# A change to a kernel

A Trainium2 kernel in raw Bass. Each change is traced through the code before it is run; then its result is given, and at the end why.

## The inputs

From the reference program:

~~~python
D_MODEL = 1024
BATCH = 1
SEQ = 256
DEPTH = 1
D_MIX = D_MODEL
D_A = D_MIX // 2
D_B = D_MIX - D_A
A_GROUPS = 8
A_GROUP_DIM = D_A // A_GROUPS
CHUNK = 128
B_HEADS = 8
HEAD_DIM = D_B // B_HEADS
DILATED_BRANCHES = ((128, 1), (512, 4), (2048, 16))
ROPE_THETA = 10000.0
D_IN = 2 * D_A + 3 * D_B
N_KEYS = 128
N_EXPERTS = N_KEYS * N_KEYS
PEER_HEADS = 8
PEER_TOPK = 16
D_KEY = 256
PEER_TOKEN_BLOCK = 128
EPS = 1e-6
DEPTH_2 = 2
CHUNK_2 = 64
QBLOCK = 128
HEAD_DIM_2 = 64
HEADS_A = 8
HEADS_B = 8
WIDTH_A = HEADS_A * HEAD_DIM_2
WIDTH_B = HEADS_B * HEAD_DIM_2
D_MIX_2 = WIDTH_A + WIDTH_B
IDX_HEADS = 8
IDX_DIM = 64
TOPK_MAX = 256
N_BUCKETS = 32
MAX_DISTANCE = 128
ALPHA = (2.0 * DEPTH_2) ** 0.25
DN_BETA = (8.0 * DEPTH_2) ** -0.25
LN_EPS = 1e-5
SPLIT_SIZES = (WIDTH_A, WIDTH_A, WIDTH_A, WIDTH_A,
               WIDTH_B, WIDTH_B, WIDTH_B, WIDTH_B,
               IDX_HEADS * IDX_DIM, IDX_DIM, IDX_HEADS)
N_IN = int(sum(SPLIT_SIZES))
def setup_inputs(seed=0):
    out = dict(first_inputs(seed))
    for name, value in second_inputs(seed + 1).items():
        if name != "x":
            out[name + "_2"] = value
    return out
def setup_inputs(seed=0):
    import zlib
    import numpy as np
    out = dict(_drawn_inputs(seed))
    spreads = {}
    factors = {'ln_v_g': 3.63,
     'ln_v_b': 3.498,
     'b_spatial': 3.227,
     'out_norm_a_g': 3.397,
     'out_norm_b_g': 3.49,
     'norm2_g': 3.085,
     'final_norm_g': 2.819,
     'rel_bias_2': 6.848}
    for name, (base, spread) in spreads.items():
        noise = np.random.default_rng([zlib.crc32(name.encode()), seed]).standard_normal(out[name].shape)
        drawn = base * np.exp(spread * noise) if base else spread * noise
        out[name] = __import__('jax').numpy.asarray(drawn.astype(out[name].dtype))
    for name, factor in factors.items():
        out[name] = (out[name] * factor).astype(out[name].dtype)
    return out
~~~

## The kernel

This version passes the check below. Parts that the changes do not touch are left out, as marked.

~~~python
import math
from contextlib import ExitStack
import numpy as np
import concourse.bass as bass
from concourse import mybir
F32 = mybir.dt.float32
F32R = mybir.dt.float32r
F16 = mybir.dt.float16
U32 = mybir.dt.uint32
ALU = mybir.AluOpType
ACT = mybir.ActivationFunctionType
AX = mybir.AxisListType
P = 128
T = 256
NB = T // P
D = 1024
KC = D // P
HD = 64
NH = 8
NK = 128
TOPK = 16
LAYERS = 2
EPS = 1e-6
LN_EPS = 1e-5
SCALE = HD ** -0.5
ALPHA = (2.0 * LAYERS) ** 0.25
BIG = 1e30
# ... lines 28 to 36 stand in the diff
GATE_PARTS = 2
GATE_SCALE = 2.0 ** 14
# ... lines 39 to 45 left out
def constants():
# ... lines 47 to 52 left out
    rows = lambda a: a.reshape(NB, P, -1).transpose(1, 0, 2).reshape(P, -1)
# ... lines 54 to 75 left out
    where, at = {}, 0
# ... lines 77 to 79 left out
    return where, np.concatenate([np.asarray(a, np.float32) for a in parts.values()], 1)
EARLY = 2 * NB * HD + NB * T + SPAN
U_IN = 0
U_OUT = U_IN + 20
U_QUERY = U_OUT + 8
U_PEER1 = U_QUERY + 16
U_AMID = U_PEER1 + U_AHEAD
U_DOWN = U_PEER1 + NK
U_LAYER = U_DOWN + NK
# ... lines 89 to 95 stand in the diff
def first_plan():
    before = {3: [("relative", 0)], 10: [("turned", 0)], 11: [("scores", 0)], 13: [("scores", 1), ("exps", 0)],
# ... lines 98 to 110 left out
LAYER_GROUPS = ["qI", "kI", "qA", "kA", "qB", "kB", "vB", "vA", "gA", "gB"]
def layer_plan():
    before = {6: [("turn_w", 0)], 7: [("index", 0), ("top", 0)], 9: [("index", 1)], 10: [("bias", 0)],
              14: [("stick_z", 0)], 15: [("stick_z", 1)], 16: [("top", 1), ("stick_exp", 0)], 17: [("stick_exp", 1)],
              18: [("stick_ln", 0)], 19: [("stick_ln", 1)],
              20: [("stick_sp", 0), ("stick_sp", 1)], 21: [("tail", 0)], 22: [("tail", 1)],
              23: [("tail_exp", 0), ("scores", 0)], 24: [("tail_exp", 1)], 25: [("exps", 0)],
              27: [("probs", 0), ("bias", 1)], 28: [("values", 0)], 29: [("scores", 1)],
# ... lines 119 to 121 left out
        for part in range(1 if name == "kI" else 4):
# ... lines 123 to 126 left out
def amid_after(quad):
    if quad == QUADS - 1:
        return AMID - 1
# ... lines 130 to 136 stand in the diff
    if g < G_QUERY:
        return U_OUT + 4 * (g - G_OUT + 1)
    if g < G_LAYER:
        return U_QUERY + 4 * (g - G_QUERY + 1)
    layer, j = divmod(g - G_LAYER, G_PER_LAYER)
# ... lines 142 to 148 stand in the diff
        sb = lambda name, shape, dt=F32: ctx.enter_context(nc.sbuf_tensor(name, shape, dt))
        psum = lambda name, shape: ctx.enter_context(nc.psum_tensor(name, shape, F32))
        sem = lambda name: ctx.enter_context(nc.semaphore(name))
        def home(first):
# ... lines 153 to 160 stand in the diff
        def const(name):
            first, n = where[name]
            return cst_early[:, first:first + n] if first < EARLY else cst[:, first - EARLY:first - EARLY + n]
        ident, iota, suffix, ones = const("ident"), const("iota"), const("suffix"), const("ones")
# ... lines 165 to 168 left out
        X = sb("X", [P, NB, D])
        home(192)
        XTh = sb("XTh", [P, KC, T], F32R)
        XTl = sb("XTl", [P, KC, T], F32R)
        gain = sb("gain", [P, 4, KC])
        RB = sb("RB", [P, T])
        GF = sb("GF", [KC, P])
# ... lines 176 to 178 left out
        ring = sb("ring", [P, SLOTS, UNIT])
        ringh = sb("ringh", [P, SLOTS, UNIT], F32R)
        ringl = sb("ringl", [P, SLOTS, UNIT], F32R)
# ... lines 182 to 184 left out
        lsum = sb("lsum", [P, NB, NH])
        rsum = sb("rsum", [P, NB, NH])
# ... lines 187 to 194 stand in the diff
        m8 = sb("m8", [P, 8])
        GP = sb("GP", [P, GATE_PARTS, T], F16)
        ln_eps = sb("ln_eps", [P, 1])
        at = [0]
        def place(n):
            v = flat[:, at[0]:at[0] + n]
            at[0] += n
            assert at[0] <= NK * T
            return v
        XN = place(2048).rearrange("p (b d) -> p b d", b=NB)
# ... lines 205 to 221 left out
        SM1 = place(2048).rearrange("p (h s) -> p h s", h=NH)
        assert at[0] <= 24576
# ... lines 224 to 230 stand in the diff
        CAND = WK.rearrange("p b n k -> p (b n k)").rearrange("p (b h k) -> p b h k", b=NB, h=NH)
        V16 = place(512).rearrange("p (b n k) -> p b n k", b=NB, n=2 * NH)
        IX = place(512).bitcast(U32).rearrange("p (b n k) -> p b n k", b=NB, n=2 * NH)
        IXF = place(512).rearrange("p (b n k) -> p b n k", b=NB, n=2 * NH)
        SC = place(256).rearrange("p (b h k) -> p b h k", b=NB, h=NH)
        CI = place(256).bitcast(U32).rearrange("p (b h k) -> p b h k", b=NB, h=NH)
# ... lines 237 to 242 stand in the diff
        KW, KD = place(256), PICKT[:, 2, :]
        TM = [place(1024).rearrange("p (b d) -> p b d", b=NB) for _ in range(4)]
        VAT, GAT, VBT, GBT = TM
# ... lines 246 to 255 left out
        XTF = XN.rearrange("p b d -> p (b d)").rearrange("p (c t) -> p c t", c=KC)
        W4 = psum("W4", [P, 4, 512])
        A4 = psum("A4", [P, 4, 512])
        IOTA, TG = A4[:, 0, 0:P], A4[:, 2:4, 0:T]
        CF = W4[:, 3, :].rearrange("p (a b h k) -> p a b h k", a=2, b=NB, h=NH)
        EQ = A4[:, :, :].rearrange("p b n -> p (b n)").rearrange("p (h k j) -> p h k j", h=NH, k=TOPK)
# ... lines 262 to 267 stand in the diff
        unit_used = sem("unit_used")
        rest_in = sem("rest_in")
# ... lines 270 to 273 left out
        dve_step, act_step = sem("dve_step"), sem("act_step")
        sq_done, sqrt_done, rows_ready = sem("sq_done"), sem("sqrt_done"), sem("rows_ready")
        tr_done, tr_act, tr_dve = sem("tr_done"), sem("tr_act"), sem("tr_dve")
# ... lines 277 to 281 left out
        gmax_ready, gexp_done, pick_ready, pickT_done, pickT_ready = (sem(n) for n in (
            "gmax_ready", "gexp_done", "pick_ready", "pickT_done", "pickT_ready"))
        u_gelu = sem("u_gelu")
# ... lines 285 to 292 stand in the diff
        rel_done, rel_out = sem("rel_done"), sem("rel_out")
        z_done, z_ready, z_ln, sp_ready, tail_done, tail_sub, stick_exp, stick_done = (sem(n) for n in (
# ... lines 295 to 301 left out
        hi_done, lo_done, tr_lo = sem("hi_done"), sem("lo_done"), sem("tr_lo")
# ... lines 303 to 306 left out
        hh_done, hl_done = sem("hh_done"), sem("hl_done")
# ... lines 308 to 310 left out
        def _(sp):
# ... lines 312 to 363 left out
        def _(pool):
# ... lines 365 to 369 left out
            def split_low(u):
                slot = u % SLOTS
                pool.wait_ge(hi_done, u + 1)
                pool.tensor_tensor(ringl[:, slot, :], ring[:, slot, :], ringh[:, slot, :].bitcast(F32), ALU.subtract)\
                    .then_inc(lo_done, 1)
            for u in range(U_PEER1):
                split_low(u)
                if u == 0:
                    pool.dma_start(cst_early, consts[:, 0:EARLY]).then_inc(small_in[0], 16)
                if u == SLOTS - 1:
                    pool.dma_start(LV, rows[:, 0:1024]).then_inc(small_in[2], 16)
                    pool.dma_start(bias_s[:], bsT).then_inc(small_in[3], 16)
                if u == 2 * SLOTS:
                    pool.dma_start(WST.rearrange("p g q -> p (g q)"), wsT).then_inc(wst_in, 16)
                    pool.dma_start(keysT.rearrange("p a k -> p (a k)"), skT).then_inc(wst_in, 16)
# ... lines 385 to 390 stand in the diff
                if u == 4 * SLOTS:
# ... lines 392 to 405 stand in the diff
            pool.wait_ge(lo_done, U_LAYER + SLOTS - 1)
            split_low(U_LAYER + SLOTS - 1)
            pool.wait_ge(skew_out, 16)
            pool.dma_start(BT, bass.AP(skewed.tensor, T - P - 1, [[TABLE, P], [SPAN, NH], [1, 3 * P]])).then_inc(bias_in, 16)
# ... lines 410 to 418 left out
        def _(pe):
# ... lines 420 to 424 left out
            def product(dst, stationary, moving, start, stop):
                passes = ((0, 0), (0, 1), (1, 0))
                for n, (a, b) in enumerate(passes):
                    last = pe.matmul(dst, stationary[a], moving[b], start=start and n == 0, stop=stop and n == 2,
                                     skip_group_check=True)
                return last
# ... lines 431 to 621 left out
                return last
# ... lines 623 to 634 stand in the diff
            def ahead(i, s):
                pe.wait_ge(lo_done, SLOTS * i + (U_PEER1 + s + 1))
                pe.wait_ge(u_gelu, SLOTS * i + (s + 1))
                up((U_PEER1 + s) % SLOTS, s)
# ... lines 639 to 641 left out
            pe.wait_ge(pick_ready, NB)
            for a in range(3):
# ... lines 644 to 649 stand in the diff
            for q in range(QUADS):
                if q < 2:
                    pe.wait_ge(u_gelu, SLOTS + U_AHEAD - 2 + q)
# ... lines 653 to 662 left out
                if j is not None:
                    if j == 0:
                        pe.wait_ge(u_gelu, SLOTS + U_AHEAD)
                    pe.wait_ge(lo_done, U_AMID + j + 1)
                    if j >= 2:
                        pe.wait_ge(amid_gelu, j - 1)
# ... lines 669 to 676 stand in the diff
            down((U_DOWN + 1) % SLOTS, 1)
            with pe.Fori(0, DOWN_TURNS) as i:
                for n in range(2, 8):
                    pe.wait_ge(lo_done, 6 * i + (U_DOWN + n + 1))
                    pe.wait_ge(hl_done, 6 * i + (n + 1))
                    down((U_DOWN + n) % SLOTS, n % 2)
            for n in range(6 * DOWN_TURNS + 2, NK):
                pe.wait_ge(lo_done, U_DOWN + n + 1)
                pe.wait_ge(hl_done, n + 1)
                down((U_DOWN + n) % SLOTS, n % 2, final=n == NK - 1)
                if n == TURN_AT:
# ... lines 688 to 695 stand in the diff
                if layer:
# ... lines 697 to 708 left out
                for step, arg in layer_plan():
                    r = NB * (layer + 1) + (arg if step in ("scores", "probs", "values") else 0)
                    keys = P * (arg + 1) if step in ("index", "scores") else 0
                    if step == "unit":
                        n, j, part = arg
# ... lines 714 to 723 left out
                        if LAYER_GROUPS[j] == "kI":
# ... lines 725 to 727 left out
                            for k in range(KC):
                                pe.matmul(A4[:, b0, 0:T], wh[:, k, :], XTh[:, k, :], start=k == 0, stop=False,
                                          skip_group_check=True)
# ... lines 731 to 859 left out
        def _(act):
            steps = [0]
            squares = [0]
            def step(ins):
                ins.then_inc(act_step, 1)
                steps[0] += 1
                act.wait_ge(act_step, steps[0])
# ... lines 867 to 968 left out
            act.dma_start(x_kept.rearrange("(b p) d -> p b d", p=P), X[:]).then_inc(x_saved, 16)
# ... lines 970 to 976 left out
            for tb in range(NB):
                act.wait_ge(keys_done, tb + 1)
                act.activation(SS[:, tb, 0:8, :].rearrange("p n k -> p (n k)"),
# ... lines 980 to 1007 stand in the diff
            def last_hots(quad):
# ... lines 1009 to 1012 left out
                act.wait_ge(hot_abs, (4 - HOTS_BY_VECTOR) * (quad + 1))
                hot = FIRST_HOT[:, quad % 2, HOTS_BY_VECTOR:4, :]
                act.activation(hot, hot, ACT.Relu, scale=-1.0, bias=1.0).then_inc(hot_act, 1)
            def copy_gates(quad):
                c = U_AHEAD + finished_before(quad)
                act.wait_ge(gate_dve, quad + 3)
                act.activation(H[:, c:NK, 4 * quad:4 * quad + 4],
                               W4[:, quad % 2, :].rearrange("p (t e) -> p e t", t=4)[:, c:NK, :],
                               ACT.Copy, scale=1.0 / GATE_SCALE).then_inc(gate_act, 1)
            act.nop().then_inc(gate_act, 2)
# ... lines 1023 to 1065 stand in the diff
                    act.wait_ge(unit_used, 6 * i + (U_DOWN + n + 1))
                    column_high(6 * i + (n + 2), n % 2)
                    next_high(6 * i + (U_DOWN + n + 1), 32 * i + 16 * (u // SLOTS + 1), u % SLOTS)
            step(act.activation(primer[:, 0:1], zeros[:, 0:1], ACT.Sqrt))
# ... lines 1070 to 1089 stand in the diff
                rms(tb, W4[:, 2 * tb:2 * tb + 2, :].rearrange("p a b -> p (a b)"), MIX[:, tb, :], D, 0)
            for layer in range(LAYERS):
# ... lines 1092 to 1096 left out
                for step_name, arg in layer_plan():
# ... lines 1098 to 1105 left out
                    elif step_name == "out":
# ... lines 1107 to 1120 left out
                        else:
                            for tb in range(NB):
                                scale = 1.0 if layer else stat[:, tb, 3:4]
# ... lines 1124 to 1169 left out
        def _(dve):
            steps = [0]
            roots = [0]
            def step(ins):
                ins.then_inc(dve_step, 1)
                steps[0] += 1
                dve.wait_ge(dve_step, steps[0])
# ... lines 1177 to 1286 left out
            for tb in range(NB):
# ... lines 1288 to 1297 left out
                dve.scalar_tensor_tensor(out=stat[:, tb, 1:2], in0=stat[:, tb, 4:5], scalar=1.0 / D, in1=stat[:, tb, 7:8],
                                         op0=ALU.mult, op1=ALU.add).then_inc(mean_in, 1)
                if tb:
                    dve.wait_ge(grp_free[G_OUT % 2], 2 * (G_OUT // 2 + 1))
                    dve.wait_ge(grp_free[(G_OUT + 1) % 2], 2 * ((G_OUT + 1) // 2 + 1))
                    dve.nop().then_inc(kept, NB)
# ... lines 1304 to 1309 stand in the diff
                dve.tensor_copy(QT[:, 4 * n + 2:4 * n + 4, :], A8[:, 4 * (g % 2) + 2:4 * (g % 2) + 4, :])\
                    .then_inc(grp_free[g % 2], 1)
            for tb in range(NB):
                dve.wait_ge(keys_done, tb + 1)
                dve.tensor_copy(SS[:, tb, 8:16, :].rearrange("p n k -> p (n k)"),
                                (W4, A4)[tb][:, 2:4, :].rearrange("p a b -> p (a b)")).then_inc(keys_dve, 1)
# ... lines 1316 to 1318 left out
            def top16(values, indices, src, work, n):
# ... lines 1320 to 1329 left out
                step(last)
# ... lines 1331 to 1337 stand in the diff
                pairs = V16[:, tb, :, :].rearrange("p (h a) k -> p h a k", a=2)
# ... lines 1339 to 1344 left out
                dve.tensor_tensor(PICK[:, 2, tb, :].rearrange("p (h k) -> p h k", h=NH), SC[:, tb, :, :],
                                  SC[:, tb, :, 0:1].broadcast_to([P, NH, TOPK]), ALU.subtract).then_inc(gmax_ready, 1)
# ... lines 1347 to 1350 left out
                for a in range(2):
                    step(dve.tensor_tensor(EQ, CF[:, a, tb, :, :].unsqueeze(3).broadcast_to([P, NH, TOPK, TOPK]),
                                           iota[:, 0:TOPK].unsqueeze(1).unsqueeze(1).broadcast_to([P, NH, TOPK, TOPK]),
# ... lines 1354 to 1373 stand in the diff
                first, s = 4 * quad, quad % 2
# ... lines 1375 to 1384 left out
            def apply_gates(quad):
                c = U_AHEAD + finished_before(quad)
                if c > U_AHEAD:
                    dve.wait_ge(col_done, c - U_AHEAD)
                h = H[:, 0:c, 4 * quad:4 * quad + 4]
# ... lines 1390 to 1398 stand in the diff
                    .then_inc(col_done, 1)
# ... lines 1400 to 1403 left out
            dve.wait_ge(u_gelu, SLOTS + U_AHEAD)
            for q in range(QUADS):
                dve.wait_ge(gate_done, q + 1)
# ... lines 1407 to 1422 stand in the diff
            column_low(0, 0)
            column_low(1, 1)
            finish_amid(AMID - 1)
# ... lines 1426 to 1442 stand in the diff
                    dve.wait_ge(tr_act, high_seen[0] + at + 1)
                    ins = dve.scalar_tensor_tensor(out=XTl[:, c, :], in0=XTF[:, c, :], scalar=gain[:, 3, c:c + 1],
                                                   in1=XTh[:, c, :].bitcast(F32), op0=ALU.mult, op1=ALU.subtract)
# ... lines 1446 to 1459 stand in the diff
            for tb in range(NB):
# ... lines 1461 to 1463 left out
            for tb in range(NB):
                dve.wait_ge(v_back, tb + 1)
                dve.scalar_tensor_tensor(out=X[:, tb, :], in0=W4[:, 2 * tb:2 * tb + 2, :].rearrange("p a b -> p (a b)"),
                                         scalar=stat[:, tb, 3:4], in1=FG, op0=ALU.mult, op1=ALU.mult).then_inc(x_back, 1)
            dve.wait_ge(x_back, NB)
            for layer in range(LAYERS):
# ... lines 1470 to 1581 left out
                def add_half(tb, half):
                    g = g0 + 10 + half
                    c = slice(half * 512, (half + 1) * 512)
                    dve.scalar_tensor_tensor(out=X[:, tb, c], in0=X[:, tb, c], scalar=ALPHA,
                                             in1=A4[:, 2 * (g % 2) + tb, :], op0=ALU.mult, op1=ALU.add,
                                             accum_out=stat[:, tb, 8 + half:9 + half]).then_inc(grp_free[g % 2], 1)
# ... lines 1588 to 1611 left out
def kernel(**inputs):
# ... lines 1613 to 1618 left out
    w2 = a["w_in_2"]
    starts = [4096, 0, 512, 2048, 2560, 3072, 1024, 1536, 3584]
    host = {
        "x": a["x"],
# ... lines 1623 to 1629 stand in the diff
        "w_in": _groups(a["w_in"][0], 5),
# ... lines 1631 to 1636 stand in the diff
                            for w in w2]),
        "w2_wi": _np.stack([w[:, 4672:4680].reshape(KC, P, NH).transpose(1, 0, 2) for w in w2], 1).reshape(P, -1),
        "w_out2": _np.stack([_groups(w, 2) for w in a["w_out_2"]]),
# ... lines 1640 to 1654 left out
~~~

## The check

Each version is built for the chip and then run in the instruction-level simulator with its race detector on. The run must end, and the outputs must be finite and agree with the reference within bounds. A version can fail by a data race, a semaphore race, a deadlock, NaN or inf, wrong values, a read of memory that it has not written, or a refusal by the build. The simulator fills memory that was never written with NaN and refuses most reads of bytes that still belong to an earlier tile.

## Change 1, to the kernel above

~~~diff
--- before.py
+++ after.py
@@ -28,9 +28,13 @@
 GONE = 3e38
 SLOTS = 3
 UNIT = 1024
-U_AHEAD = 66
-BEFORE_PICKS = U_AHEAD - 2 * SLOTS
-QUADS = T // 4
+TD = 224
+TS = T - TD
+HP_END = 2 * TD + TS
+U_AHEAD = 75
+BEFORE_PICKS = 39
+LOWS_BY_POOL = 42
+QUADS = TD // 4
 AMID = NK - U_AHEAD
 FIRST_AMID = 1
 DOWN_TURNS = 20
@@ -89,7 +93,15 @@
 UNITS_PER_LAYER = 9 * 4 + 1 + 8
 U_KI = [U_LAYER + layer * UNITS_PER_LAYER + 4 for layer in range(LAYERS)]
 TURN_AT = 6 * DOWN_TURNS + 2
+FOLD_AT = TURN_AT + 2
 FIRST_CHUNKS = [4, 5, 6, 7, 0, 1, 2, 3]
+FIRST_COLUMN = [7, 6, 0, 1, 3, 5, 2, 4]
+PICK_ORDER = (1, 0)
+GROUPS = P // TS
+GATHERS = NK // GROUPS
+GATHER_SLOTS = 3
+DOTS_AT_ONCE = 3
+DOTS_AHEAD = DOTS_AT_ONCE + (U_AHEAD - LOWS_BY_POOL) // 2
 G_OUT, G_QUERY, G_LAYER, G_PER_LAYER = 5, 7, 11, 12
 FIRST_GROUPS = ["q", "k", "v", "v_a", "u_a"]
 FIRST_COLUMNS = (2, 3, 4, 1, 0)
@@ -130,7 +142,21 @@
     j = quad - FIRST_AMID
     return j if 0 <= j < AMID - 1 else None
 def finished_before(quad):
-    return max(0, quad - FIRST_AMID - 1)
+    return min(max(0, quad - FIRST_AMID - 1), AMID - 1)
+def gated_before(j):
+    return TD if j == AMID - 1 else 4 * min(FIRST_AMID + j + 2, QUADS)
+def dot_after(quad):
+    k, r = divmod(quad - 2, 4)
+    return DOTS_AHEAD + k if r == 0 and k >= 0 and DOTS_AHEAD + k < GATHERS else None
+def gathered_after(n):
+    if n < 2:
+        return DOTS_AHEAD + n + 1
+    k, r = divmod(n - 6, 4)
+    g = DOTS_AHEAD + GATHER_SLOTS + k
+    return g if r == 0 and k >= 0 and g < GATHERS + GATHER_SLOTS else None
+def added_after(col):
+    k, r = divmod(col, 3)
+    return GATHERS + k if r == 2 and k < GATHERS else None
 def units_through(g):
     if g < G_OUT:
         return U_IN + 4 * (g + 1)
@@ -142,7 +168,7 @@
     return U_LAYER + layer * UNITS_PER_LAYER + (4 if j == 0 else 4 * j + 1)
 def seat(h):
     return (h % 2) * (NH // 2) + h // 2
-def program(nc, x, consts, cols, rows, wsT, bsT, skT, w_in, w_out, w_query, exp_u, exp_v, w2, w2_ki, w2_wi, w_out2,
+def program(nc, x, consts, cols, rows, wsT, bsT, skT, w_in, w_out, w_query, exp_u, exp_u_rows, exp_v, w2, w2_ki, w2_wi, w_out2,
             lng2, rel_bias, scratch, skewed, x_kept, out):
     where, _ = constants()
     with ExitStack() as ctx:
@@ -153,8 +179,8 @@
             n = (first - (nc.sbuf_base + 31) // 32 * 32) % 512
             if n:
                 sb(f"gap{nc.sbuf_base}", [P, n // 4])
-        H = sb("H", [P, NK, T])
-        flat = H[:, :, :].rearrange("p a b -> p (a b)")
+        flat = sb("H", [P, NK * T])
+        H = flat[:, 0:NK * TD].rearrange("p (a t) -> p a t", t=TD)
         n_const = sum(n for _, n in where.values())
         cst = sb("cst", [P, n_const - EARLY])
         cst_early = flat[:, 24576:24576 + EARLY]
@@ -187,8 +213,7 @@
         PICKT = sb("PICKT", [P, 3, T])
         gs = sb("gs", [P, NB, 2, NH])
         home(192)
-        Hh = sb("Hh", [P, 2, T], F32R)
-        Hl = sb("Hl", [P, 2, T], F32R)
+        HP = sb("HP", [P, 2, 512], F32R)
         WI = sb("WI", [P, NB, NH])
         zeros = sb("zeros", [P, P])
         primer = sb("primer", [P, 1])
@@ -224,7 +249,7 @@
         halves = X[:, :, :].rearrange("p b d -> p (b d)").bitcast(F16)
         FIRST_HOT = halves[:, 0:2 * 4 * P].rearrange("p (s n e) -> p s n e", s=2, n=4)
         GATED_HOT = halves[:, 2 * 4 * P:2 * 4 * P * (1 + GATE_PARTS)].rearrange("p (s n a e) -> p s n a e", s=2, n=4, a=GATE_PARTS)
-        at[0] = U_AHEAD * T
+        at[0] = 60 * TD
         QT = place(4096).rearrange("p (n t) -> p n t", n=2 * NH)
         SS = place(4096).rearrange("p (b n k) -> p b n k", b=NB, n=2 * NH)
         WK = place(4096).rearrange("p (b n k) -> p b n k", b=NB, n=2 * NH)
@@ -237,6 +262,15 @@
         CH = IX.rearrange("p b (a h) k -> p a b h k", a=2)
         PICK = place(768).rearrange("p (a b n) -> p a b n", a=3, b=NB)
         CWK = QT.rearrange("p n t -> p (n t)").rearrange("p (b h k) -> p b h k", b=NB, h=NH)
+        assert at[0] <= NK * TD
+        at[0] = NK * TD
+        GATHERED = [place(D) for _ in range(GATHER_SLOTS)]
+        XB = place(D)
+        ACC = XB
+        GAIN_ROW = GATHERED[0]
+        E = GATHERED[2].bitcast(U32)[:, 0:P]
+        IDX = RB[:, 0:32].bitcast(U32)
+        ZD, GQ, GA, SEL = (RB[:, 32 * n:32 * n + 32] for n in range(1, 5))
         at[0] = shared_end
         FT = [place(1024).rearrange("p (c t) -> p c t", c=4) for _ in range(5)]
         QIT, QAT, KAT, QBT, KBT = FT
@@ -262,6 +296,7 @@
         SECOND = A4[:, 0, 0:P].rearrange("p (h k) -> p h k", h=NH)
         W8 = W4[:, :, :].rearrange("p b (c t) -> p (b c) t", c=2)
         A8 = A4[:, :, :].rearrange("p b (c t) -> p (b c) t", c=2)
+        DOWN = [W4[:, 0, :], W4[:, 1, :], W4[:, 2, :], W4[:, 3, :], A4[:, 2, :], A4[:, 3, :], A4[:, 0, :], A4[:, 1, :]]
         const_in = sem("const_in")
         small_in = [sem(f"small_in{n}") for n in range(4)]
         slot_in = [sem(f"slot_in{n}") for n in range(SLOTS)]
@@ -285,8 +320,11 @@
         hot_ready, gate_done, gate_act, gate_dve = sem("hot_ready"), sem("gate_done"), sem("gate_act"), sem("gate_dve")
         hot_act, hot_abs = sem("hot_act"), sem("hot_abs")
         col_done = sem("col_done")
-        h_final, xt_done, xt_kept, v_done, v_back, end_gain = (sem(n) for n in (
-            "h_final", "xt_done", "xt_kept", "v_done", "v_back", "end_gain"))
+        h_final, xt_kept, v_done, v_back, end_gain = (sem(n) for n in ("h_final", "xt_kept", "v_done", "v_back", "end_gain"))
+        row_in, xb_set, xb_in, idx_set, idx_in, gq_in, zd_gelu = (sem(n) for n in (
+            "row_in", "xb_set", "xb_in", "idx_set", "idx_in", "gq_in", "zd_gelu"))
+        gath_in = [sem(f"gath_in{n}") for n in range(GATHER_SLOTS)]
+        gath_used = sem("gath_used")
         r1_ready, pair_done = sem("r1_ready"), sem("pair_done")
         r_ready, rb_done, rb_ready, x_back = sem("r_ready"), sem("rb_done"), sem("rb_ready"), sem("x_back")
         end_turned, end_kept = sem("end_turned"), sem("end_kept")
@@ -385,6 +423,11 @@
                     pool.dma_start(GF[:], bass.AP(rows.tensor, D, [[P, KC], [1, P]])).then_inc(end_gain, 16)
                 if u == 3 * SLOTS:
                     pool.dma_start(cst[:, P:], consts[:, EARLY + P:]).then_inc(rest_in, 16)
+                    pool.dma_start(GAIN_ROW[P - TS:P, :], rows[P - TS:P, 2048:3072]).then_inc(row_in, 16)
+                if u == U_QUERY + 2 * SLOTS:
+                    pool.wait_ge(xb_set, 1)
+                    for q in range(GROUPS - 1):
+                        pool.dma_start(XB[q * TS:(q + 1) * TS, :], XB[P - TS:P, :]).then_inc(xb_in, 16)
                 if u == SLOTS:
                     pool.wait_ge(rel_out, 1)
                     pool.dma_start(scratch, relrow[0:NH, :]).then_inc(bias_out, 16)
@@ -392,14 +435,40 @@
                     pool.wait_ge(bias_out, 16)
                     pool.dma_start(bass.AP(skewed.tensor, 0, [[TABLE + 1, P], [1, TABLE]]),
                                    bass.AP(scratch.tensor, 0, [[0, P], [1, TABLE]])).then_inc(skew_out, 16)
-            with pool.Fori(0, NK // SLOTS) as i:
-                for s in range(SLOTS):
-                    slot = (U_PEER1 + s) % SLOTS
-                    pool.wait_ge(hi_done, SLOTS * i + (U_PEER1 + s + 1))
-                    pool.tensor_tensor(ringl[:, slot, :], ring[:, slot, :], ringh[:, slot, :].bitcast(F32), ALU.subtract)\
-                        .then_inc(lo_done, 1)
-            for u in range(U_PEER1 + NK // SLOTS * SLOTS, U_DOWN + SLOTS):
+            def gather(g):
+                if g >= GATHER_SLOTS:
+                    pool.wait_ge(gath_used, g - GATHER_SLOTS + 1)
+                table = exp_u_rows if g < GATHERS else exp_v.rearrange("a b d -> (a b) d")
+                j = g % GATHERS
+                pool.indirect_dma_start(GATHERED[g % GATHER_SLOTS], None, table,
+                                        bass.IndirectOffsetOnAxis(IDX[:, j:j + 1], axis=0))\
+                    .then_inc(gath_in[g % GATHER_SLOTS], 16)
+            for u in range(U_PEER1, U_PEER1 + LOWS_BY_POOL):
                 split_low(u)
+                if u == U_PEER1 + LOWS_BY_POOL - 12:
+                    pool.wait_ge(idx_set, 1)
+                    for q in range(GROUPS):
+                        pool.dma_start(IDX[q * TS:(q + 1) * TS, :], E[P - TS:P, q * GATHERS:(q + 1) * GATHERS])\
+                            .then_inc(idx_in, 16)
+                if u == U_PEER1 + LOWS_BY_POOL - 8:
+                    pool.wait_ge(idx_in, 16 * GROUPS)
+                    pool.wait_ge(xb_in, 16 * (GROUPS - 1))
+                    for g in range(GATHER_SLOTS):
+                        gather(g)
+            pool.wait_ge(pick_ready, NB)
+            for q in range(GROUPS):
+                pool.dma_start(GQ[q * TS:(q + 1) * TS, :], PICK[P - TS:P, 2, 1, q * GATHERS:(q + 1) * GATHERS])\
+                    .then_inc(gq_in, 16)
+            for g in range(GATHER_SLOTS, DOTS_AHEAD + 1):
+                gather(g)
+            pool.wait_ge(lo_done, U_AMID)
+            for u in range(U_AMID, U_DOWN + SLOTS):
+                split_low(u)
+                g = gathered_after(u - U_AMID)
+                if g is not None:
+                    gather(g)
+            for g in range(GATHERS + GATHER_SLOTS, 2 * GATHERS):
+                gather(g)
             pool.wait_ge(unit_used, U_LAYER)
             pool.dma_start(FG, rows[:, 1024:2048]).then_inc(ln_in, 16)
             pool.dma_start(LNW, lng2[0]).then_inc(ln_in, 16)
@@ -623,12 +692,14 @@
             def up(slot, bank):
                 up_part(slot, W4[:, bank, 0:T], range(KC)).then_inc(unit_used, 1)
             def down(slot, part, first=False, final=False):
-                for m in FIRST_CHUNKS if final else range(KC):
+                for m in FIRST_CHUNKS if final else FIRST_COLUMN if first else range(KC):
                     f = slice(m * P, (m + 1) * P)
-                    if first and m == 4:
+                    if first and m == 2:
                         pe.wait_ge(col_done, AMID)
-                    last = product(A8[:, m, :], (ringh[:, slot, f], ringl[:, slot, f]), (Hh[:, part, :], Hl[:, part, :]),
-                                   first and m % 2 == 0, final and m % 2 == 1)
+                    pe.matmul(DOWN[m][:, 0:2 * TD], ringh[:, slot, f], HP[:, part, 0:2 * TD], start=first, stop=False,
+                              skip_group_check=True)
+                    last = pe.matmul(DOWN[m][:, TD:HP_END], ringl[:, slot, f], HP[:, part, TD:HP_END], start=False, stop=final,
+                                     skip_group_check=True)
                     if final and m in FIRST_CHUNKS[1:-1:2]:
                         last.then_inc(pair_done, 1)
                 last.then_inc(unit_used, 1)
@@ -644,6 +715,8 @@
                 for tb in range(NB):
                     last = pe.transpose(A8[:, a, tb * P:(tb + 1) * P], PICK[:, a, tb, :], ident)
             last.then_inc(pickT_done, 1)
+            pe.wait_ge(end_gain, 16)
+            pe.transpose(A8[:, 3, 0:KC], GF[:], ident[0:KC, 0:KC]).then_inc(end_turned, 1)
             for s in range(SLOTS):
                 ahead(U_AHEAD // SLOTS - 1, s)
             pe.wait_ge(pickT_ready, 1)
@@ -669,8 +742,6 @@
                     up((U_AMID + j) % SLOTS, 2 + j % 2)
             pe.wait_ge(lo_done, U_DOWN + 1)
             pe.wait_ge(hl_done, 1)
-            pe.wait_ge(end_gain, 16)
-            pe.transpose(W4[:, 0, 0:KC], GF[:], ident[0:KC, 0:KC]).then_inc(end_turned, 1)
             down(U_DOWN % SLOTS, 0, first=True)
             pe.wait_ge(lo_done, U_DOWN + 2)
             pe.wait_ge(hl_done, 2)
@@ -688,8 +759,13 @@
                     pe.wait_ge(x_in, 32)
                     for c in range(KC):
                         for tb in range(NB):
-                            last = pe.transpose(W8[:, c, tb * P:(tb + 1) * P], X[:, tb, c * P:(c + 1) * P], ident)
-                    last.then_inc(xt_done, 1)
+                            pe.matmul(DOWN[c][:, TD + tb * P:TD + (tb + 1) * P], X[:, tb, c * P:(c + 1) * P], ident,
+                                      start=False, stop=False, skip_group_check=True)
+                if n == FOLD_AT:
+                    pe.wait_ge(gath_used, 2 * GATHERS)
+                    for c in range(KC):
+                        pe.matmul(DOWN[c][:, 2 * TD:HP_END], ACC[:, c * P:(c + 1) * P], SEL, start=False, stop=False,
+                                  skip_group_check=True)
             unit[0] = U_LAYER
             grp[0] = G_LAYER
             for layer in range(LAYERS):
@@ -980,28 +1056,32 @@
                                (W4, A4)[tb][:, 0:2, :].rearrange("p a b -> p (a b)"), ACT.Copy).then_inc(keys_act, 1)
             act.nop().then_inc(u_gelu, SLOTS)
             step(act.activation(primer[:, 0:1], zeros[:, 0:1], ACT.Gelu_apprx_tanh))
-            def ahead_high(i, s):
-                slot = (U_PEER1 + s) % SLOTS
-                act.wait_ge(slot_in[slot], 16 * i + 16 * ((U_PEER1 + s) // SLOTS + 2))
-                act.activation(ringh[:, slot, :], ring[:, slot, :], ACT.Copy).then_inc(hi_done, 1)
-            def ahead_gelu(i, s):
-                act.activation(H[:, bass.ds(SLOTS * i + s, 1), :].rearrange("p a t -> p (a t)"), W4[:, s, 0:T],
+            def ahead_high(i, col):
+                u = U_PEER1 + col
+                act.wait_ge(slot_in[u % SLOTS], 16 * i + 16 * (u // SLOTS + 2))
+                act.activation(ringh[:, u % SLOTS, :], ring[:, u % SLOTS, :], ACT.Copy).then_inc(hi_done, 1)
+            def ahead_gelu(i, col):
+                act.activation(H[:, bass.ds(SLOTS * i + col, 1), :].rearrange("p a t -> p (a t)"), W4[:, col % SLOTS, 0:TD],
                                ACT.Gelu_apprx_tanh).then_inc(u_gelu, 1)
-            def ahead(i, s):
-                act.wait_ge(unit_used, SLOTS * i + (U_PEER1 + s + 1))
-                ahead_high(i, s)
-                ahead_gelu(i, s)
+            def ahead(i, col):
+                act.wait_ge(unit_used, SLOTS * i + (U_PEER1 + col + 1))
+                ahead_high(i, col)
+                ahead_gelu(i, col)
+            act.activation(HP[:, :, 2 * TD:HP_END], zeros[:, 0:TS].unsqueeze(1).broadcast_to([P, 2, TS]), ACT.Copy)
             with act.Fori(0, BEFORE_PICKS // SLOTS) as i:
                 for s in range(SLOTS):
                     ahead(i, s)
-            for tb in range(NB):
-                act.wait_ge(gmax_ready, tb + 1)
+            for n, tb in enumerate(PICK_ORDER):
+                act.wait_ge(gmax_ready, n + 1)
                 act.activation(PICK[:, 2, tb, :], PICK[:, 2, tb, :], ACT.Exp).then_inc(gexp_done, 1)
-            for s in range(SLOTS):
-                ahead(BEFORE_PICKS // SLOTS, s)
+            with act.Fori(0, (U_AHEAD - BEFORE_PICKS) // SLOTS - 1) as i:
+                for s in range(SLOTS):
+                    ahead(i, BEFORE_PICKS + s)
             act.wait_ge(pickT_done, 1)
             act.activation(PICKT[:, 0:2, :].rearrange("p a t -> p (a t)"), A8[:, 0:2, :].rearrange("p a t -> p (a t)"), ACT.Copy)\
                 .then_inc(pickT_ready, 1)
+            act.wait_ge(end_turned, 1)
+            act.activation(gain[:, 3, :], A8[:, 3, 0:KC], ACT.Copy).then_inc(end_kept, 1)
             act.wait_ge(rest_in, 16)
             act.wait_ge(pickT_ready, 1)
             act.activation(IOTA, iota, ACT.Copy).then_inc(iota_set, 1)
@@ -1023,43 +1103,45 @@
             act.wait_ge(x_saved, 16)
             def column_high(col, part):
                 act.wait_ge(h_final, col + 1)
-                act.activation(Hh[:, part, :], H[:, bass.ds(col, 1), :].rearrange("p a t -> p (a t)"), ACT.Copy)\
+                act.activation(HP[:, part, TD:2 * TD], H[:, bass.ds(col, 1), :].rearrange("p a t -> p (a t)"), ACT.Copy)\
                     .then_inc(hh_done, 1)
             def next_high(unit, slot_count, slot):
                 act.wait_ge(unit_used, unit)
                 act.wait_ge(slot_in[slot], slot_count)
                 act.activation(ringh[:, slot, :], ring[:, slot, :], ACT.Copy).then_inc(hi_done, 1)
-            ahead(BEFORE_PICKS // SLOTS + 1, 0)
+            ahead(0, U_AHEAD - 3)
             last_hots(0)
-            ahead(BEFORE_PICKS // SLOTS + 1, 1)
+            ahead(0, U_AHEAD - 2)
             last_hots(1)
             act.wait_ge(unit_used, U_PEER1 + U_AHEAD)
-            ahead_gelu(BEFORE_PICKS // SLOTS + 1, 2)
-            ahead_high(BEFORE_PICKS // SLOTS + 1, 2)
+            ahead_gelu(0, U_AHEAD - 1)
+            ahead_high(0, U_AHEAD - 1)
+            act.wait_ge(gq_in, 16 * GROUPS)
             for q in range(QUADS):
                 act.wait_ge(gate_done, q + 1)
                 if q + 2 < QUADS:
                     last_hots(q + 2)
                 copy_gates(q)
+                if q == QUADS - 4:
+                    act.wait_ge(gath_used, GATHERS)
+                    act.activation(ZD, ZD, ACT.Gelu_apprx_tanh).then_inc(zd_gelu, 1)
                 if q == QUADS - 1:
                     column_high(0, 0)
                     column_high(1, 1)
                 j = amid_after(q)
                 if j is not None:
-                    gated = 4 * min(FIRST_AMID + j + 2, QUADS)
+                    gated = gated_before(j)
                     act.wait_ge(unit_used, U_AMID + j + 1)
                     if j >= 2:
                         act.wait_ge(col_done, j - 1)
-                    if gated < T:
-                        act.activation(H[:, U_AHEAD + j, gated:T], W4[:, 2 + j % 2, gated:T], ACT.Gelu_apprx_tanh)\
+                    if gated < TD:
+                        act.activation(H[:, U_AHEAD + j, gated:TD], W4[:, 2 + j % 2, gated:TD], ACT.Gelu_apprx_tanh)\
                             .then_inc(rest_gelu, 1)
                     act.activation(TG[:, j % 2, 0:gated], W4[:, 2 + j % 2, 0:gated], ACT.Gelu_apprx_tanh)\
                         .then_inc(amid_gelu, 1)
                     u = U_AMID + j + SLOTS
                     next_high(u - SLOTS + 1, 16 * (u // SLOTS + 1), u % SLOTS)
             act.dma_start(X[:], x_kept.rearrange("(b p) d -> p b d", p=P)).then_inc(x_in, 16)
-            act.wait_ge(end_turned, 1)
-            act.activation(gain[:, 3, :], W4[:, 0, 0:KC], ACT.Copy).then_inc(end_kept, 1)
             with act.Fori(0, DOWN_TURNS) as i:
                 for n in range(6):
                     u = U_DOWN + n + SLOTS
@@ -1070,20 +1152,27 @@
             for n in range(6 * DOWN_TURNS, NK - 1):
                 u = U_DOWN + n + SLOTS
                 act.wait_ge(unit_used, U_DOWN + n + 1)
-                if TURN_AT < n <= TURN_AT + 4:
-                    b = n - TURN_AT - 1
-                    act.wait_ge(xt_done, 1)
-                    act.wait_ge(hl_done, KC)
-                    act.activation(XTF[:, 2 * b:2 * b + 2, :], W8[:, 2 * b:2 * b + 2, :], ACT.Copy).then_inc(xt_kept, 1)
+                if n == TURN_AT:
+                    act.wait_ge(hl_done, -(-KC * T // TD))
+                    act.activation(XTF[:, :, TD:T], zeros[:, 0:TS].unsqueeze(1).broadcast_to([P, KC, TS]), ACT.Copy)
                 if n + 2 < NK:
                     column_high(n + 2, n % 2)
                 next_high(U_DOWN + n + 1, 16 * (u // SLOTS + 1), u % SLOTS)
             split[0] = U_LAYER + SLOTS - 1
             act.wait_ge(end_kept, 1)
-            for at, c in enumerate(FIRST_CHUNKS):
-                act.wait_ge(v_done, at + 1)
-                act.activation(XTh[:, c, :], XTF[:, c, :], ACT.Copy, scale=gain[:, 3, c:c + 1]).then_inc(tr_act, 1)
-                if at == 3:
+            for p in range(KC // 2 + 1):
+                if p < KC // 2 - 1:
+                    act.wait_ge(pair_done, p + 1)
+                elif p == KC // 2 - 1:
+                    act.wait_ge(unit_used, U_LAYER)
+                for c in FIRST_CHUNKS[2 * p:2 * p + 2]:
+                    act.activation(XTF[:, c, 0:TD], DOWN[c][:, 0:TD], ACT.Copy).then_inc(xt_kept, 1)
+                if p:
+                    for at in range(2 * p - 2, 2 * p):
+                        c = FIRST_CHUNKS[at]
+                        act.wait_ge(v_done, at + 1)
+                        act.activation(XTh[:, c, :], XTF[:, c, :], ACT.Copy, scale=gain[:, 3, c:c + 1]).then_inc(tr_act, 1)
+                if p == KC // 2 - 1:
                     split_high(U_LAYER + SLOTS)
             for tb in range(NB):
                 act.wait_ge(v_back, tb + 1)
@@ -1304,6 +1393,9 @@
                 r = inverse_root(tb, 0)
                 dve.tensor_scalar(XN[:, tb, :], X[:, tb, :], r, None, ALU.mult).then_inc(rows_ready, 1)
             transposed_low(3, 1)
+            dve.wait_ge(row_in, 16)
+            dve.tensor_tensor(XB[P - TS:P, :], XN[P - TS:P, 1, :], GAIN_ROW[P - TS:P, :], ALU.mult).then_inc(xb_set, 1)
+            dve.tensor_reduce(SEL, ident.rearrange("p (q i) -> p i q", q=GROUPS), AX.X, ALU.add)
             for n in range(4):
                 g = G_QUERY + n
                 dve.wait_ge(unit_used, units_through(g))
@@ -1331,7 +1423,7 @@
                 for k in range(n):
                     last = dve.max_index(indices(k)[:, 8:16], values(k)[:, 8:16], work(k))
                 step(last)
-            for tb in range(NB):
+            for tb in PICK_ORDER:
                 top16(lambda n: V16[:, tb, n, :], lambda n: IX[:, tb, n, :], lambda n: SS[:, tb, n, :],
                       lambda n: WK[:, tb, n, :], 2 * NH)
                 dve.tensor_copy(IXF[:, tb, :, :], IX[:, tb, :, :])
@@ -1354,20 +1446,42 @@
                                            ALU.is_equal))
                     step(dve.tensor_tensor(EQ, EQ, idx[:, :, a, :].unsqueeze(2).broadcast_to([P, NH, TOPK, TOPK]), ALU.mult))
                     step(dve.tensor_reduce(PICK[:, a, tb, :], EQ.rearrange("p h k j -> p (h k) j"), AX.X, ALU.add))
-            for tb in range(NB):
-                dve.wait_ge(gexp_done, tb + 1)
+                if tb:
+                    dve.scalar_tensor_tensor(out=E[P - TS:P, :], in0=PICK[P - TS:P, 0, tb, :], scalar=float(NK),
+                                             in1=PICK[P - TS:P, 1, tb, :], op0=ALU.mult, op1=ALU.add).then_inc(idx_set, 1)
+            def dot(g):
+                dve.wait_ge(gath_in[g % GATHER_SLOTS], 16 * (g // GATHER_SLOTS + 1))
+                rows_in = GATHERED[g % GATHER_SLOTS]
+                dve.scalar_tensor_tensor(out=rows_in, in0=rows_in, scalar=1.0, in1=XB, op0=ALU.mult, op1=ALU.mult,
+                                         accum_out=ZD[:, g:g + 1]).then_inc(gath_used, 1)
+            dve.wait_ge(xb_in, 16 * (GROUPS - 1))
+            for g in range(DOTS_AT_ONCE):
+                dot(g)
+            for n, tb in enumerate(PICK_ORDER):
+                dve.wait_ge(gexp_done, n + 1)
                 gk = PICK[:, 2, tb, :].rearrange("p (h k) -> p h k", h=NH)
                 step(dve.tensor_reduce(gs[:, tb, 0, :], gk, AX.X, ALU.add))
                 step(dve.reciprocal(gs[:, tb, 1, :], gs[:, tb, 0, :]))
                 dve.tensor_tensor(gk, gk, gs[:, tb, 1, :].unsqueeze(2).broadcast_to([P, NH, TOPK]), ALU.mult)\
                     .then_inc(pick_ready, 1)
-            dve.wait_ge(pickT_done, 1)
-            for a in range(GATE_PARTS):
-                scale = 1.0 if a else GATE_SCALE
-                step(dve.tensor_scalar(GP[:, a, :], A8[:, 2, :], scale, None, ALU.mult))
-                if a + 1 < GATE_PARTS:
-                    step(dve.scalar_tensor_tensor(out=A8[:, 2, :], in0=A8[:, 2, :], scalar=scale, in1=GP[:, a, :],
-                                                  op0=ALU.mult, op1=ALU.subtract))
+            def gates_split():
+                dve.wait_ge(pickT_done, 1)
+                for a in range(GATE_PARTS):
+                    scale = 1.0 if a else GATE_SCALE
+                    step(dve.tensor_scalar(GP[:, a, :], A8[:, 2, :], scale, None, ALU.mult))
+                    if a + 1 < GATE_PARTS:
+                        step(dve.scalar_tensor_tensor(out=A8[:, 2, :], in0=A8[:, 2, :], scalar=scale, in1=GP[:, a, :],
+                                                      op0=ALU.mult, op1=ALU.subtract))
+            dve.wait_ge(lo_done, U_PEER1 + LOWS_BY_POOL)
+            for u in range(U_PEER1 + LOWS_BY_POOL, U_AMID):
+                dve.wait_ge(hi_done, u + 1)
+                dve.tensor_tensor(ringl[:, u % SLOTS, :], ring[:, u % SLOTS, :], ringh[:, u % SLOTS, :].bitcast(F32),
+                                  ALU.subtract).then_inc(lo_done, 1)
+                n = u - U_PEER1 - LOWS_BY_POOL
+                if n % 2:
+                    dot(DOTS_AT_ONCE + n // 2)
+                if u == U_AMID - SLOTS:
+                    gates_split()
             dve.wait_ge(pickT_ready, 1)
             dve.nop().then_inc(gate_dve, 2)
             def hots(quad):
@@ -1390,9 +1504,9 @@
                 dve.scalar_tensor_tensor(out=h, in0=W4[:, quad % 2, :].rearrange("p (t e) -> p e t", t=4)[:, 0:c, :],
                                          scalar=1.0 / GATE_SCALE, in1=h, op0=ALU.mult, op1=ALU.mult).then_inc(gate_dve, 1)
             def finish_amid(j):
-                col, gated = U_AHEAD + j, 4 * min(FIRST_AMID + j + 2, QUADS)
+                col, gated = U_AHEAD + j, gated_before(j)
                 dve.wait_ge(amid_gelu, j + 1)
-                if gated < T:
+                if gated < TD:
                     dve.wait_ge(rest_gelu, j + 1)
                 dve.wait_ge(gate_act, 2 + gated // 4)
                 dve.tensor_tensor(H[:, col, 0:gated], TG[:, j % 2, 0:gated], H[:, col, 0:gated], ALU.mult)\
@@ -1407,16 +1521,31 @@
                 apply_gates(q)
                 if q + 2 < QUADS:
                     hots(q + 2)
-                if FIRST_AMID < q < QUADS - 1:
+                if FIRST_AMID < q < FIRST_AMID + AMID:
                     finish_amid(q - FIRST_AMID - 1)
+                if dot_after(q) is not None:
+                    dot(dot_after(q))
+                if q == QUADS - 2:
+                    dve.wait_ge(zd_gelu, 1)
+                    dve.wait_ge(gq_in, 16 * GROUPS)
+                    dve.tensor_tensor(GA, ZD, GQ, ALU.mult)
             def next_low(unit, slot):
                 dve.wait_ge(hi_done, unit)
                 dve.tensor_tensor(ringl[:, slot, :], ring[:, slot, :], ringh[:, slot, :].bitcast(F32), ALU.subtract)\
                     .then_inc(lo_done, 1)
             def column_low(col, part):
                 dve.wait_ge(hh_done, col + 1)
-                dve.tensor_tensor(Hl[:, part, :], H[:, bass.ds(col, 1), :].rearrange("p a t -> p (a t)"),
-                                  Hh[:, part, :].bitcast(F32), ALU.subtract).then_inc(hl_done, 1)
+                dve.tensor_tensor(HP[:, part, 0:TD], H[:, col, :], HP[:, part, TD:2 * TD].bitcast(F32), ALU.subtract)\
+                    .then_inc(hl_done, 1)
+            def add_gathered(g):
+                dve.wait_ge(gath_in[g % GATHER_SLOTS], 16 * (g // GATHER_SLOTS + 1))
+                dve.wait_ge(gath_used, g)
+                rows_in, gate = GATHERED[g % GATHER_SLOTS], GA[:, g - GATHERS:g - GATHERS + 1]
+                if g == GATHERS:
+                    dve.tensor_scalar(ACC, rows_in, gate, None, ALU.mult).then_inc(gath_used, 1)
+                else:
+                    dve.scalar_tensor_tensor(out=ACC, in0=rows_in, scalar=gate, in1=ACC, op0=ALU.mult, op1=ALU.add)\
+                        .then_inc(gath_used, 1)
             dve.wait_ge(gate_dve, 2 + QUADS)
             dve.wait_ge(col_done, AMID - 1)
             dve.nop().then_inc(h_final, NK - 1)
@@ -1426,17 +1555,14 @@
             dve.wait_ge(col_done, AMID)
             dve.nop().then_inc(h_final, 1)
             dve.wait_ge(lo_done, U_DOWN + SLOTS)
-            with dve.Fori(0, DOWN_TURNS) as i:
-                for n in range(6):
-                    u = U_DOWN + n + SLOTS
-                    column_low(6 * i + (n + 2), n % 2)
-                    next_low(6 * i + (u + 1), u % SLOTS)
-            for n in range(6 * DOWN_TURNS, NK):
+            for n in range(NK):
                 u = U_DOWN + n + SLOTS
                 if n + 2 < NK:
                     column_low(n + 2, n % 2)
                 if u < U_LAYER + 1:
                     next_low(u + 1, u % SLOTS)
+                if added_after(n) is not None:
+                    add_gathered(added_after(n))
             dve.wait_ge(end_kept, 1)
             def first_low(chunks):
                 for at, c in enumerate(chunks):
@@ -1446,14 +1572,11 @@
                     if c % 2:
                         ins.then_inc(tr_lo, 1)
                 high_seen[0] += len(chunks)
-            dve.wait_ge(xt_kept, 4)
             for p in range(KC // 2 + 1):
-                if p < KC // 2 - 1:
-                    dve.wait_ge(pair_done, p + 1)
-                else:
-                    dve.wait_ge(unit_used, U_LAYER)
-                for c in FIRST_CHUNKS[2 * p:2 * p + 2]:
-                    dve.tensor_tensor(XTF[:, c, :], A8[:, c, :], XTF[:, c, :], ALU.add).then_inc(v_done, 1)
+                for at in range(2 * p, min(2 * p + 2, KC)):
+                    c = FIRST_CHUNKS[at]
+                    dve.wait_ge(xt_kept, at + 1)
+                    dve.tensor_tensor(XTF[:, c, :], DOWN[c][:, TD:HP_END], XTF[:, c, :], ALU.add).then_inc(v_done, 1)
                 if p:
                     first_low(FIRST_CHUNKS[2 * p - 2:2 * p])
             next_low(U_LAYER + 2, (U_LAYER + 1) % SLOTS)
@@ -1623,7 +1746,8 @@
         "consts": constants()[1],
         "cols": _np.concatenate([columns(a["norm1_g"][0]), columns(a["norm2_g"][0]),
                                  columns(_np.concatenate([a["out_norm_a_g"][0], a["out_norm_b_g"][0]]))], 1),
-        "rows": _np.broadcast_to(_np.concatenate([a["ln_v_g"][0], a["ln_v_b"][0], a["final_norm_g"]]), (P, 2048)),
+        "rows": _np.broadcast_to(_np.concatenate([a["ln_v_g"][0], a["ln_v_b"][0], a["final_norm_g"], a["norm2_g"][0]]),
+                                 (P, 3072)),
         "wsT": a["w_spatial"][0].transpose(2, 0, 1).reshape(P, NH * P),
         "bsT": a["b_spatial"][0].T,
         "skT": a["sub_keys"][0].transpose(2, 0, 1).reshape(P, 2 * NK),
@@ -1631,6 +1755,7 @@
         "w_out": _groups(a["w_out"][0], 2),
         "w_query": _groups(a["w_query"][0], 4),
         "exp_u": a["expert_u"][0].reshape(NK, NK, KC, P).transpose(1, 3, 2, 0).reshape(NK, P, KC * P),
+        "exp_u_rows": a["expert_u"][0],
         "exp_v": a["expert_v"][0].reshape(NK, NK, D),
         "w2": _np.stack([_groups(_np.concatenate([w[:, s:s + 512] for s in starts], 1), 9) for w in w2]),
         "w2_ki": _np.stack([_np.concatenate([w[:, 4608:4672]] * 2, 1).reshape(KC, P, P).transpose(1, 0, 2).reshape(P, UNIT)
~~~

### Trace

1. Hunks in order.
- Constants: TD=224, TS=32, HP_END=480, U_AHEAD=75, AMID=53, QUADS=56, GATHERS=32, DOTS_AHEAD=19, FOLD_AT=124.
- Plans: `finished_before` capped at 52; `dot_after`, `gathered_after`, `added_after` are new.
- Memory: H is [P,128,224] inside `flat`; HP replaces Hh/Hl; QT starts at 60*TD; GATHERED, XB/ACC and E lie above NK*TD; IDX, ZD, GQ, GA, SEL lie in RB.
- DOWN takes all eight PSUM banks; new semaphores.
- Pool: GAIN_ROW, XB, IDX, GQ copies, 64 gathers; lows of ring columns 42..74 move to DVE.
- PE: two-matmul `down`, GF transpose moved to A8[:,3], X added by matmul, ACC folded through SEL.
- ACT: longer ahead loop, zero fills, ZD gelu, copies out of DOWN.
- DVE: E, dots, GA, ACC, final add. Host: `rows` 3072 wide, `exp_u_rows`.

2. Space and overlap. NK*TD=28672, plus 4×1024 gives 32768=NK*T, which meets `assert at[0] <= NK * T`. QT starts at 13440, SS 17536, WK 21632, V16 25728, IX 26240, IXF 26752, SC 27264, CI 27520. Lines 237 to 239 are left out; with CF's source in IX, PICK follows near 27776 and ends 28544, under 28672. HP is 4096 bytes per partition, equal to Hh plus Hl. H columns 60..74 cover 13440..16800, inside QT/CWK. ACT writes them after its `gmax_ready` waits; whether every CWK read precedes `gmax_ready` depends on lines left out.

3. Gather counts. Pool issues g=0..2, then 3..19. `gathered_after` gives 20, 21 at n=0, 1 and 22+k at n=6+4k, up to 34 at n=54 (n runs to 55); then 35..63. DVE dots: 0..2, then 3+n//2 for odd n≤31, so 3..18, then `dot_after` gives 19 at q=2, 20 at q=6, 31 at q=50. Gather g waits `gath_used >= g-2`. Gather 19 needs dot 16, inside the lows loop. Gather 22 (n=6) needs dot 19 at q=2, gather 34 needs dot 31 at q=50. Could pool block lows that quad q needs? Amid unit j=q-1 needs low n=j; low 7 follows gather 22, and dot 19 needs only quad 2. Gathers 20, 21 need dots 17, 18, also in the lows loop. No cycle. `added_after` gives 32 at n=2 and 63 at n=95, ahead of FOLD_AT's wait for 64.

4. Early cycle. Dots 0..2 come before the `gexp_done` waits. They need gathers issued after pool low 34, which needs `hi_done`; ACT reaches column 38 before waiting on `gmax_ready`. Pool lows to 41 need highs to 41; `ahead_high` at column 38 produces unit +3=41. The counts meet exactly. Pool then waits `pick_ready`, which DVE raises before its lows.

5. E aliases GATHERED[2]. Gather 2 follows `pool.wait_ge(idx_in, 64)`, which follows `idx_set`. GAIN_ROW is GATHERED[0]: the XB multiply raises `xb_set`, pool waits on it. Closed. The E instruction reads `PICK[..,1,tb,:]` after `step(...)` waits; all operands start at partition 96.

6. lo_done has two writers. DVE waits `lo_done >= U_PEER1+42` before its first increment; pool waits `lo_done >= U_AMID` before resuming; DVE waits `U_DOWN + SLOTS` again. The handovers are ordered.

7. RB reuse. SEL is written by `dve.tensor_reduce(SEL, ...)` after `transposed_low(3, 1)` with no increment. Whether PE or ACT uses RB earlier rests on left-out lines. The PE read at FOLD_AT follows `gath_used >= 64`, raised by later DVE instructions.

8. GA. `dve.tensor_tensor(GA, ZD, GQ, ALU.mult)` carries no increment. Its first reader, `add_gathered(32)`, takes GA as a pointer scalar on the same engine. Between them DVE waits `gate_dve >= 2+QUADS`, raised by `apply_gates(55)`, a later DVE instruction. The Trainium skill, "PSUM — Partial Sum Buffer", states that the VectorE queue is strict FIFO, and that engine-attached updates fire on completion. That wait covers GA. ZD: ACT waits `gath_used >= 32` at q=52, dot 31 at q=50; `zd_gelu` guards the DVE read. ACC overwrites XB after `gath_used >= 32`.

9. ACT zero fill of `HP[:, :, 448:480]` has no increment, but later ACT completions (`hh_done`, through `hl_done`) precede `down`. The XTF fill waits `hl_done >= 10` (2048/224 rounded up), which covers the first ten H columns if XN starts at `flat` 0; ACT's own earlier `column_high` reads precede `hh_done`, which DVE waited on. DVE reads XTF after `xt_kept`, from later ACT copies.

10. Moved transpose. `pe.transpose(A8[:, 3, 0:KC], ...)` writes A4 bank 1, which also holds A8[:,2]. It is issued straight after the pick transposes; `pickT_done` fires before it. Who reads bank 1 on `pickT_done` alone? `gates_split` on DVE: `dve.wait_ge(pickT_done, 1)`, then reads and writes `A8[:, 2, :]`, at u=U_AMID-3 (ring column 72). Is it ordered after the transpose? It follows `dve.wait_ge(hi_done, u+1)` for column 72. That high comes from ACT's `ahead` at column 69, after `unit_used` for column 69. PE issues the transpose after the loop over columns to 71 (`ahead(24, s)` follows it). So the high for 72 does not depend on the transpose, nor on `end_turned`: ACT waits `end_turned` only after its loop ends at column 71.

11. Testing step 10 further. PE's pick transposes wait `pick_ready`; lines 639 to 641 presumably end the loop at 71, and ahead(71) needs low 71 from DVE. Then transposes, `pickT_done`, GF transpose. DVE does low 72, then `gates_split` waits `pickT_done` and reads bank 1 at once, while PE writes `A8[:, 3, 0:8]` as its very next instruction, on all 128 partitions. No wait on `end_turned` appears on DVE. Also ACT's `act.activation(gain[:, 3, :], A8[:, 3, 0:KC])` waits only `end_turned`, and reads bank 1 while DVE runs three stepped instructions on `A8[:, 2, :]`; nothing orders ACT against them. The same skill page states that two engines on one bank and quadrant collide, even at disjoint columns and reads against reads. In the earlier version ACT read A8[:,0:2] (bank 0) and DVE bank 1, apart. This bank conflict is new, and the three accesses are released by the same event.

12. `down` accumulation. The first matmul with start clears the bank and writes columns 0..447; the second adds on 224..447 and overwrites 448..479 with lo×0. X matmuls add on 224..479. Fold adds on 448..479. Final sum: XTF[0:224]=hi·lo, plus DOWN[224:480]. Shapes fit 512. After `pair_done`, ACT reads DOWN[c] and DVE follows through `xt_kept`. First-column order puts W4 banks 0, 1 early, behind `hl_done`, which follows the gate waits.

13. Weighing. Counts, values and deadlock checks close. The unordered accesses to A4 bank 1 (PE transpose and ACT copy of `A8[:, 3]` against DVE on `A8[:, 2]`) stand on every schedule, and come before the down phase. The bytes are disjoint, so the finding rests on the detector tracking banks. A build refusal on the indirect DMA or the uint32 output would come earlier but no printed line shows one. The forecast is a PSUM bank race.

Verdict before the run: it fails with a data race (chance of passing: 27 in 100).

### Result

The version failed with a data race.

~~~text
PsumBankConflict: PSUM bank conflict (core 0): DVE READ(A4) and the earlier PE WRITE(A4) both use PSUM bank 5, partitions 0-31, and nothing orders them: the earlier instruction is PE instruction #2666 and engine DVE is only synchronized with PE instructions through #2665.
Prior Instruction I-2376 :  PE Matmult wait:S[end_gain]>=16 out=[dt.float32@A4_set+768:[[2048, 128], [1, 8]]] in=[dt.float32@cst_set:[[1408, 8], [1, 8]], dt.float32@GF_set:[[128, 8], [1, 128]]] start_tensor_calc=True stop_tensor_calc=True is_transpose=True tile_size=(32, 128) tile_position=(0, 0)  update:S[end_turned]++1
Current Instruction I-9664 : DVE TensorScalarPtr wait:S[pickT_done]>=1 out=[dt.float16@GP_set:[[512, 128], [1, 256]]] in=[dt.float32@A4_set+512:[[2048, 128], [1, 256]], 16384] op0=AluOpType.mult reverse0=False op1=AluOpType.bypass reverse1=False apply_transpose=False is_tensor_scalar_addr=False is_scalar_tensor_tensor=False is_tensor_tensor_scan=False negate_second_output=False  update:S[dve_step]++1
~~~

## Trying a fix

Steps 10 and 11 found it: PE #2666 is the `GF` transpose into `A8[:, 3]`, while `pickT_done` synchronizes DVE only through #2665. Waiting for `end_kept` in `gates_split` orders both that write and ACT's gain read before DVE's bank 5 accesses.

~~~diff
--- before.py
+++ after.py
@@ -1466,5 +1466,5 @@
                     .then_inc(pick_ready, 1)
             def gates_split():
-                dve.wait_ge(pickT_done, 1)
+                dve.wait_ge(end_kept, 1)
                 for a in range(GATE_PARTS):
                     scale = 1.0 if a else GATE_SCALE
~~~

`end_kept` follows ACT's gain copy, which waits for `end_turned`; PE raises that after all pick transposes, so `pickT_done` is implied. No cycle appears: PE and ACT reach these instructions needing lows only through column 71, and DVE has issued low 72 before waiting. The count stays one. The chief risk is a later hidden fault, in the `RB` or end-phase reuse that rests partly on left-out lines. Chance of passing: 64 in 100.

The patched version passed the check.

The run confirms that waiting for `end_kept` closes the reported conflict and hangs nothing; the patched version was not run on a chip. The patch cures the fault, covering the PE write and ACT's gain read, and gives up `gates_split` overlapping them and ACT's copy of `A8[:, 0:2]`, which ACT makes before the gain read. The forecast's "needing lows only through column 71" guesses at left-out lines 639 to 641. Moving the transpose to a bank that no other engine uses at that point was another place to mend; the bank of `A8[:, 0:2]` would not do, because ACT reads it on `pickT_done` alone.

## Why change 1 failed

The Trainium skill, "PSUM — Partial Sum Buffer", states the rule: two engines on one bank and quadrant at once collide, even at disjoint columns. In the earlier kernel `pickT_done` was enough, because the transpose came just before the first `down`, behind `pe.wait_ge(hl_done, 1)`, and wrote `W4[:, 0, 0:KC]`.

A chip could be harmed when the accesses overlap in time, with `PSUM_COLLISION` and wrong reads (not run).

The trace in hindsight. Steps 10 and 11 decided it and named the pair that the message reports. The close of step 11, "released by the same event", is not exact: DVE is released by `pickT_done`, the PE transpose follows it in program order behind `end_gain`, and ACT's copy waits for `end_turned`.

Step 2 is false in "Lines 237 to 239 are left out": the diff prints them as `CH`, `PICK` and `CWK`, so PICK spans exactly 27776 to 28544.

PE's ahead loop ending at column 71 rested on left-out lines 639 to 641. Step 10 needed PE to issue column 69 before the transpose, since otherwise the wait for the high of column 72 would order DVE after it; the message, with DVE synchronized only through #2665, bears this out. Step 7 (RB) and the CWK reads in step 2 also rested on left-out lines; the patched version passed without a report on either.

The message shows that the detector tracks banks, and that the build accepts the indirect DMA and the uint32 output. The second clash, ACT's copy of `A8[:, 3]` against `gates_split`, was not reported; in the patched version it is ordered by `end_kept`.

To carry over. When a PSUM write or read moves to a free slice of a view such as `A8`, convert the slice to its bank and list every other engine's access to that bank in the same quadrants. Check that waits, direct or through another engine, order each one either before the moved instruction or after it; a wait on the instruction just before the moved one does not put an access after it.
